# A change to a kernel

A Trainium2 kernel in Tile. Each change is traced through the code before it is run; then its result is given, and at the end why.

## The inputs

From the reference program:

~~~python
D_MODEL = 2048
BATCH = 1
SEQ = 256
DEPTH = 2
MEM_LEN = 256
N_BRANCH = 4
BRANCH_W = 1024
POOL_GROUPS = 4
POOL_WINDOWS = (2, 4, 8, 16)
POOL_GW = BRANCH_W // POOL_GROUPS
MLA_HEADS = 8
Q_LORA = 512
KV_LORA = 512
QK_NOPE = 128
QK_ROPE = 64
QK_HEAD = QK_NOPE + QK_ROPE
V_HEAD = 128
ROPE_THETA = 10000.0
CONV_W = 3
XATTN_HEADS = 4
XATTN_HEAD_DIM = BRANCH_W // XATTN_HEADS
Q_BLOCK = 128
EPS = 1e-6
IN_SPLITS = (BRANCH_W, BRANCH_W, Q_LORA, KV_LORA, QK_ROPE, BRANCH_W, BRANCH_W, BRANCH_W, BRANCH_W, BRANCH_W, BRANCH_W, BRANCH_W, N_BRANCH * D_MODEL)
N_IN = 9 * BRANCH_W + Q_LORA + KV_LORA + QK_ROPE + N_BRANCH * D_MODEL
kernel_name = 'hybrid_gated_pool_mla_conv_memxattn'
_drawn_inputs = setup_inputs
def setup_inputs(seed: int = 0) -> dict:
    key = jax.random.key(seed)
    ks = jax.random.split(key, 24)
    f32 = jnp.float32
    def nrm(k, shape, scale):
        return jax.random.normal(k, shape, f32) * scale
    def gain(k, shape):
        return 1.0 + 0.02 * jax.random.normal(k, shape, f32)
    offs = jax.random.randint(ks[2], (BATCH, 1), 0, 4096, dtype=jnp.int32)
    positions = offs + jnp.arange(SEQ, dtype=jnp.int32)[None, :]
    return {
        'x': nrm(ks[0], (BATCH, SEQ, D_MODEL), 1.0),
        'mem': nrm(ks[1], (BATCH, MEM_LEN, D_MODEL), 1.0),
        'positions': positions,
        'norm_g': gain(ks[3], (DEPTH, D_MODEL)),
        'w_in': nrm(ks[4], (DEPTH, D_MODEL, N_IN), D_MODEL ** -0.5),
        'gate_b': nrm(ks[5], (DEPTH, N_BRANCH * D_MODEL), 0.02),
        'pool_w': nrm(ks[6], (DEPTH, POOL_GROUPS, POOL_GW, POOL_GW), POOL_GW ** -0.5),
        'pool_scale': gain(ks[7], (DEPTH, BRANCH_W)),
        'q_a_norm_g': gain(ks[8], (DEPTH, Q_LORA)),
        'kv_a_norm_g': gain(ks[9], (DEPTH, KV_LORA)),
        'w_uq': nrm(ks[10], (DEPTH, Q_LORA, MLA_HEADS * QK_HEAD), Q_LORA ** -0.5),
        'w_ukv': nrm(ks[11], (DEPTH, KV_LORA, MLA_HEADS * (QK_NOPE + V_HEAD)), KV_LORA ** -0.5),
        'mla_q_norm_g': gain(ks[12], (DEPTH, QK_HEAD)),
        'mla_k_norm_g': gain(ks[13], (DEPTH, QK_HEAD)),
        'conv_w': nrm(ks[14], (DEPTH, CONV_W, BRANCH_W), CONV_W ** -0.5),
        'mem_norm_g': gain(ks[15], (DEPTH, D_MODEL)),
        'w_mem_kv': nrm(ks[16], (DEPTH, D_MODEL, 2 * BRANCH_W), D_MODEL ** -0.5),
        'xattn_q_norm_g': gain(ks[17], (DEPTH, XATTN_HEAD_DIM)),
        'xattn_k_norm_g': gain(ks[18], (DEPTH, XATTN_HEAD_DIM)),
        'w_branch': nrm(ks[19], (DEPTH, N_BRANCH, BRANCH_W, D_MODEL), BRANCH_W ** -0.5),
        'w_out': nrm(ks[20], (DEPTH, D_MODEL, D_MODEL), D_MODEL ** -0.5),
    }
def setup_inputs(seed=0):
    import zlib
    import numpy as np
    out = dict(_drawn_inputs(seed))
    spreads = {}
    factors = {'gate_b': 8.0,
     'pool_scale': 7.44,
     'q_a_norm_g': 8.0,
     'kv_a_norm_g': 8.0,
     'mla_q_norm_g': 8.0,
     'mla_k_norm_g': 8.0,
     'mem_norm_g': 8.0,
     'xattn_q_norm_g': 8.0,
     'xattn_k_norm_g': 8.0}
    for name, (base, spread) in spreads.items():
        noise = np.random.default_rng([zlib.crc32(name.encode()), seed]).standard_normal(out[name].shape)
        drawn = base * np.exp(spread * noise) if base else spread * noise
        out[name] = __import__('jax').numpy.asarray(drawn.astype(out[name].dtype))
    for name, factor in factors.items():
        out[name] = (out[name] * factor).astype(out[name].dtype)
    return out
~~~

## The kernel

This version passes the check below. Parts that the changes do not touch are left out, as marked.

~~~python
import math
from contextlib import ExitStack
import numpy as np
import concourse.bass as bass
import concourse.tile as tile
from concourse import mybir
from concourse._compat import with_exitstack
F32 = mybir.dt.float32
F32R = mybir.dt.float32r
I32 = mybir.dt.int32
AF = mybir.ActivationFunctionType
ALU = mybir.AluOpType
AX = mybir.AxisListType
P = 128
CK = 2
D = 2048
S = 256
DEPTH = 2
KT = D // P
EPS = 1e-6
WINDOWS = (2, 4, 8, 16)
OFF = {
# ... lines 23 to 25 left out
VEC_ROWS = {
# ... lines 27 to 29 left out
NVEC = 76
# ... lines 31 to 33 left out
BRANCH_OF = {"pool": 0, "mla": 1, "conv": 2, "mem": 3}
def shape_consts():
    c = np.zeros((P, NCONST), np.float32)
    c[:, C_ID : C_ID + P] = np.eye(P, dtype=np.float32)
    q = np.arange(P)[:, None]
    k = np.arange(P)[None, :]
    diag = np.where(k <= q, 0.0, -1e30).astype(np.float32)
    c[:, C_MASK : C_MASK + P] = diag
    c[:, C_MASK + 2 * P : C_MASK + 3 * P] = diag
    t = np.arange(16)
    for g, w in enumerate(WINDOWS):
        c[:, C_FIX + 16 * g : C_FIX + 16 * (g + 1)] = (w / np.minimum(t + 1, w)).astype(np.float32)
# ... lines 46 to 51 stand in the diff
        num = 2 ** (e + 60)
        two_pi = 6283185307179586476925286766559005768394338798750211641949889
        frac = (num * 10**60 // two_pi) % 2**60
        f = frac / 2.0**60
        if f > 0.5:
            f -= 1.0
        hi = round(f * 4096) / 4096.0
        parts.append((hi, f - hi))
# ... lines 60 to 76 stand in the diff
    uid = [0]
    def nm(s):
# ... lines 79 to 85 stand in the diff
        return msp.tile([P, 512], F32, tag="ms", name=nm("ms"))
# ... lines 87 to 127 stand in the diff
        return v.rearrange("(o n) -> o n", o=1).broadcast_to([P, v.shape[0]])
    def gcol(vec, name, i):
        c = VEC_ROWS[name][0] + i
        return vec["gt"][:, c : c + 1]
    def rsqrt_mean(ss, n, inv_d):
        w = sp.tile([P, 5, n], F32, tag=f"rs{n}", name=nm("rs"), bufs=12)
        v, y, a, sh, y2 = (w[:, i, :] for i in range(5))
        V.tensor_scalar(v, ss, inv_d, EPS, ALU.mult, ALU.add)
        V.tensor_scalar(sh.bitcast(I32), v.bitcast(I32), 1, None, ALU.logical_shift_right)
        V.tensor_scalar(y.bitcast(I32), sh.bitcast(I32), -1.0, float(0x5F3759DF), ALU.mult, ALU.add)
        for _ in range(3):
            V.scalar_tensor_tensor(a, y, -0.5, y, ALU.mult, ALU.mult)
            V.tensor_tensor(a, a, v, ALU.mult)
            V.scalar_tensor_tensor(y2, a, 1.5, y, ALU.add, ALU.mult)
# ... lines 142 to 152 stand in the diff
        pool = [t2("rt") for _ in range(6)]
        used = [0]
        def w64(s):
            i = used[0]
# ... lines 157 to 159 left out
        for t in range(2):
            V.tensor_scalar(rem[:, t, :], cst[:, C_INV : C_INV + 32], posf[:, t : t + 1], None, ALU.mult)
        def rint(src, scale):
            r = w64("ri")
            V.tensor_scalar(r, src, scale, None, ALU.mult)
            r2 = w64("ri")
# ... lines 166 to 169 left out
        parts = turn_parts()
        s_hi = cp.tile([P, 2, 32], F32, name="s_hi")
        s_lo = cp.tile([P, 2, 32], F32, name="s_lo")
        for n, i in enumerate((2, 1, 0)):
# ... lines 174 to 177 left out
            hi, lo = parts[i]
# ... lines 179 to 203 left out
    def rope(dst, src, nh, tabs):
        w = t2("rp")
        m1, m2 = (w[:, 256 * i : 256 * i + 128 * nh].rearrange("p (t h a b) -> p t h a b", t=2, h=nh, a=2) for i in range(2))
        for t in range(2):
            shp = [P, nh, 2, 32]
            c = tabs["cos"][:, t : t + 1, :].unsqueeze(1).broadcast_to(shp)
            s = tabs["sin"][:, t : t + 1, :].unsqueeze(1).broadcast_to(shp)
            s4 = src[t].rearrange("p h (a b) -> p h a b", a=2)
            V.tensor_tensor(m1[:, t], s4, c, ALU.mult)
            V.tensor_tensor(m2[:, t], s4, s, ALU.mult)
# ... lines 214 to 238 stand in the diff
                    T.matmul(ps[:, t, :n], hh, hi[:, k, :], start=kk == 0, stop=False)
                    T.matmul(ps[:, t, :n], hh, lo[:, k, :], start=False, stop=False)
                    T.matmul(ps[:, t, :n], hl, hi[:, k, :], start=False, stop=kk == kt - 1)
        return ps
# ... lines 243 to 257 stand in the diff
        V.tensor_tensor(dst, ps[:, :, :S], tmp, ALU.add)
    def split(o, src):
        A.copy(o[:, :, 0, :], src)
        V.tensor_tensor(o[:, :, 1, :], src, o[:, :, 0, :].bitcast(F32), ALU.subtract)
    def transposed_operands(src, gname, vec, ntile):
        outs = []
        for f0 in range(0, ntile, 2):
            ps = ms()
            pv = ps.rearrange("p (j s) -> p j s", j=2)
            for j in range(2):
                for t in range(2):
                    T.transpose(pv[:, j, t * P : (t + 1) * P], src[:, t, (f0 + j) * P : (f0 + j + 1) * P], ident)
            o = opnd()
            if gname is None:
                split(o, pv)
            else:
                for j in range(2):
                    g = gcol(vec, gname, f0 + j)
                    A.activation(o[:, j, 0, :], pv[:, j, :], AF.Copy, scale=g)
                    V.scalar_tensor_tensor(
                        o[:, j, 1, :], pv[:, j, :], g, o[:, j, 0, :].bitcast(F32), ALU.mult, ALU.subtract
# ... lines 279 to 341 stand in the diff
                for i in range(2):
                    for t in range(2):
# ... lines 344 to 355 stand in the diff
            A.activation(sg, z[:, sl, :], AF.Sigmoid)
            V.tensor_tensor(z[:, sl, :], z[:, sl, :], sg, ALU.mult)
        return z
    def softmax_rows(src, dst, spans, r, nr):
        n = len(spans)
        w = small(4 * n, "smx").rearrange("p (i n) -> p i n", i=4)
        mx, nb, sm, rec = (w[:, i, :] for i in range(4))
        for i, (a, b) in enumerate(spans):
            V.tensor_reduce(mx[:, i : i + 1], src[:, a:b], AX.X, ALU.max)
        V.scalar_tensor_tensor(nb, mx, -1.0, r, ALU.mult, ALU.mult)
        for i, (a, b) in enumerate(spans):
            A.activation(
                dst[:, a:b], src[:, a:b], AF.Exp, bias=nb[:, i : i + 1], scale=r[:, i : i + 1], accum_out=sm[:, i : i + 1]
            )
# ... lines 370 to 399 stand in the diff
            q = xq[hd // 2]
            f0 = 2 * (hd % 2)
            ps = ms()
            for t in range(2):
                for n in range(2):
                    T.matmul(
                        ps[:, t * S : (t + 1) * S], q[:, f0 + n, t * P : (t + 1) * P], kT[:, 2 * hd + n, :],
                        start=n == 0, stop=n == 1,
                    )
            pb = tp.tile([P, 512], F32, tag="pb", name=nm("pb"), bufs=2)
# ... lines 410 to 426 left out
        return xq
    def gated_out(parts_a, parts_b):
        outs = []
        for a, b in zip(parts_a, parts_b):
            for i in range(2):
                sl = slice(2 * i, 2 * i + 2)
                V.tensor_tensor(a[:, sl, :], a[:, sl, :], b[:, sl, :], ALU.mult)
                o = opnd()
                split(o, a[:, sl, :])
# ... lines 436 to 442 stand in the diff
        r = rsqrt_mean(ss, 2, 1.0 / 512)
        cq = t4("cqn")[:, :1024].rearrange("p (t c) -> p t c", t=2)
# ... lines 445 to 453 stand in the diff
        for t in range(2):
            sumsq(ss[:, t : t + 1], ck[:, t, :512], 512)
            sumsq(kss[:, t : t + 1], ck[:, t, 512:], 64)
        r = rsqrt_mean(ss, 2, 1.0 / 512)
        for t in range(2):
            V.tensor_scalar(ck[:, t, :512], ck[:, t, :512], r[:, t : t + 1], None, ALU.mult)
        ckT = transposed_operands(ck, "kv_a_norm_g", vec, 4)
        krg = t2("krg")[:, :128].rearrange("p (t c) -> p t c", t=2)
        for t in range(2):
            V.tensor_tensor(krg[:, t, :], ck[:, t, 512:], vec["gk"][:, P:], ALU.mult)
# ... lines 464 to 505 stand in the diff
                T.transpose(pt[:, h, t * P : (t + 1) * P], qg[:, t, h, :P], ident)
        A.copy(qT, pt)
        pt = ms().rearrange("p (j s) -> p j s", j=2)
        for h in range(2):
            for t in range(2):
                T.transpose(pt[:, h, t * P : (t + 1) * P], kn[:, t, h, :], ident)
        V.tensor_copy(kT, pt)
        pt = ms().rearrange("p (j s) -> p j s", j=2)
        for i in range(2):
# ... lines 515 to 520 stand in the diff
            rs = slice(64 * h, 64 * (h + 1))
            for t in range(2):
                o = ps[:, 0:P] if t == 0 else ps[:, P : 3 * P]
                nk = P * (t + 1)
                T.matmul(o, qT[:, h, t * P : (t + 1) * P], kT[:, h, :nk], start=True, stop=False)
                T.matmul(o, rT[rs, 0, t * P : (t + 1) * P], rT[rs, 1, :nk], start=False, stop=True)
            sm = tp.tile([P, 512], F32, tag="pb", name=nm("sm"), bufs=2)[:, :384]
            V.tensor_tensor(sm, ps[:, :384], mask, ALU.add)
            softmax_rows(sm, sm, ((0, P), (P, 3 * P)), rqs[:, 2 * h : 2 * h + 2], 2)
# ... lines 530 to 534 left out
            A.copy(pT[:, :384], pp[:, :384])
            po = ms()
            T.matmul(po[:, :S], vt[:, 0, h, :], pT[:, :S], start=True, stop=False)
            T.matmul(po[:, P:S], vt[:, 1, h, :], pT[:, 2 * P : 3 * P], start=False, stop=True)
            yf = t2("yf")[:, :S]
            V.tensor_tensor(yf, po[:, :S], smz[:, (2 * hp + h) % 4, :], ALU.mult)
            A.copy(y[:, h, 0, :], yf)
            V.tensor_tensor(y[:, h, 1, :], yf, y[:, h, 0, :].bitcast(F32), ALU.subtract)
        ys.append(y)
# ... lines 544 to 551 stand in the diff
                nc.gpsimd.memset(v[:, :, :16], 0.0)
                fm_sum(v[:, :, 16:], ps)
                s = v
                sh = 1
                while sh < w:
                    n = t4("ps")[:, :544].rearrange("p (n s) -> p n s", n=2)
                    a = 2 * sh - 1
                    V.tensor_tensor(n[:, :, a:], s[:, :, a:], s[:, :, a - sh : 272 - sh], ALU.add)
                    s = n
                    sh *= 2
                fix = cst[:, C_FIX + 16 * g : C_FIX + 16 * (g + 1)].unsqueeze(1).broadcast_to([P, 2, 16])
                V.tensor_tensor(s[:, :, 16:32], s[:, :, 16:32], fix, ALU.mult)
                V.scalar_tensor_tensor(s[:, :, 16:], s[:, :, 16:], 1.0 / w, v[:, :, 16:], ALU.mult, ALU.subtract)
                o = opnd()
# ... lines 566 to 575 stand in the diff
                for j in range(2):
                    for k in range(2):
                        fm_tile(ps, j, hi, lo, mixed[g], k, 2 * i + k, j * P, k == 0, k == 1)
                y = t2("yp").rearrange("p (n s) -> p n s", n=2)
                fm_sum(y, ps)
                for j in range(2):
                    V.scalar_tensor_tensor(
                        y[:, j, :], y[:, j, :], gcol(vec, "pool_scale", 2 * g + j), sz[:, 2 * i + j, :], ALU.mult, ALU.mult
                    )
                o = opnd()
                split(o, y)
                ys.append(o)
        return ys
    def conv_branch(l, vec, h):
# ... lines 590 to 600 stand in the diff
            y = cc
            for n in range(4):
                w = [gcol(vec, "conv_w", 8 * j + 4 * b + n) for j in range(3)]
                V.tensor_scalar(y[:, n, :], u[:, n, 0:S], w[0], None, ALU.mult)
# ... lines 605 to 615 stand in the diff
        bi = BRANCH_OF[branch]
        mT = []
        for e in range(4):
# ... lines 619 to 629 stand in the diff
            else:
                V.tensor_tensor(g, g, pb, ALU.mult)
                V.tensor_tensor(mg, mg, g, ALU.add)
            if last:
# ... lines 634 to 663 stand in the diff
        y_pool = pool_branch(l, vec, h)
        gates(l, h, y_mem, "mem", merged, False, False)
        y_conv = conv_branch(l, vec, h)
# ... lines 667 to 680 stand in the diff
    import concourse.tile as _tile
# ... lines 682 to 695 stand in the diff
    with _tile.TileContext(nc) as tc:
        tile_hybrid_trunk(tc, *args)
    r = _run(nc, [arrays], core_ids=[0])
    got = tuple(r.results[0][f"out_{i}_dram"] for i in range(len(_OUTS)))
    return got[0]
~~~

## The check

Each version is built for the chip and then run in the instruction-level simulator with its race detector on. The run must end, and the outputs must be finite and agree with the reference within bounds. A version can fail by a data race, a semaphore race, a deadlock, NaN or inf, wrong values, a read of memory that it has not written, or a refusal by the build. The simulator fills memory that was never written with NaN and refuses most reads of bytes that still belong to an earlier tile. Tile gives a tile its slot at its first write; tiles of one tag take their slots in the order in which the code first writes them, while other ready work may be reordered; a deadlock over slots is found when the kernel is built.

## Change 1, to the kernel above

~~~diff
--- before.py
+++ after.py
@@ -46,6 +46,35 @@
     c[:, C_INV : C_INV + 32] = (10000.0 ** (-np.arange(0, 64, 2) / 64.0)).astype(np.float32)
     c[:, C_ONE : C_ONE + 2] = 1.0
     return c
+def weight_plan():
+    plan, off = {}, 0
+    def add(name, c0, n, nk, kt):
+        nonlocal off
+        plan[name, c0] = (off, n, nk, kt)
+        off += P * kt * n
+    def fm(name):
+        for b in range(4):
+            add("in", OFF[name] + 256 * b, 256, 4, KT)
+    for e in range(4):
+        add("mem_kv", 512 * e, 512, 2, KT)
+    add("in", OFF["cq"], 512, 2, KT)
+    for b in range(2):
+        add("in", OFF["ckv"] + 288 * b, 288, 2, KT)
+    fm("xq")
+    for hp in range(4):
+        add("uq", 384 * hp, 384, 2, 4)
+        add("ukv", 512 * hp, 512, 2, 4)
+    for name in ("mz", "xz", "pv", "pz", "cc", "cx", "cb", "cz"):
+        fm(name)
+    for b in range(2):
+        add("pool", 512 * b, 256, 4, 4)
+    for bi in range(4):
+        for e in range(4):
+            add("in", OFF["gate"] + bi * D + 512 * e, 512, 2, KT)
+            add(f"br{bi}", 512 * e, 512, 2, 8)
+    for e in range(4):
+        add("out", 512 * e, 512, 2, KT)
+    return plan, off
 def turn_parts():
     parts = []
     for e in (0, 12, 24):
@@ -60,17 +89,15 @@
     return parts
 @with_exitstack
 def tile_hybrid_trunk(
-    ctx: ExitStack, tc: tile.TileContext, x, mem, positions, norm_g, w_in, gate_b, pool_w, pool_scale,
-    q_a_norm_g, kv_a_norm_g, w_uq, w_ukv, mla_q_norm_g, mla_k_norm_g, conv_w, mem_norm_g, w_mem_kv,
-    xattn_q_norm_g, xattn_k_norm_g, w_branch, w_out, consts, out,
+    ctx: ExitStack, tc: tile.TileContext, x, xT, mem, memT, positions, vectors, mla_g, gate_b, weights, consts, out,
 ):
     nc = tc.nc
     V, A, T = nc.vector, nc.scalar, nc.tensor
     cp = ctx.enter_context(tc.tile_pool(name="cp", bufs=1))
-    big = ctx.enter_context(tc.tile_pool(name="big", bufs=1))
+    big = ctx.enter_context(tc.tile_pool(name="big", bufs=2))
     wp = ctx.enter_context(tc.tile_pool(name="wp", bufs=1))
     op = ctx.enter_context(tc.tile_pool(name="op", bufs=16))
-    tp = ctx.enter_context(tc.tile_pool(name="tp", bufs=5))
+    tp = ctx.enter_context(tc.tile_pool(name="tp", bufs=7))
     sp = ctx.enter_context(tc.tile_pool(name="sp", bufs=4))
     accp = ctx.enter_context(tc.tile_pool(name="accp", bufs=3, space=bass.MemoryType.PSUM))
     msp = ctx.enter_context(tc.tile_pool(name="msp", bufs=2, space=bass.MemoryType.PSUM))
@@ -79,7 +106,7 @@
         uid[0] += 1
         return f"{s}{uid[0]}"
     def t4(s):
-        return tp.tile([P, 1088], F32, tag="t4", name=nm(s))
+        return tp.tile([P, 1152], F32, tag="t4", name=nm(s))
     def acc():
         return accp.tile([P, 2, 512], F32, tag="acc", name=nm("acc"))
     def ms():
@@ -87,41 +114,27 @@
     def small(n, s="sm"):
         return sp.tile([P, n], F32, tag=f"s{n}", name=nm(s), bufs=12)
     def t2(s):
-        return tp.tile([P, 512], F32, tag="t2", name=nm(s), bufs=8)
+        return tp.tile([P, 512], F32, tag="t2", name=nm(s), bufs=7)
     def opnd():
         return op.tile([P, 2, 2, S], F32R, tag="op", name=nm("op"))
     cst = cp.tile([P, NCONST], F32, name="cst")
-    nc.scalar.dma_start(cst, consts)
     ident = cst[:, C_ID : C_ID + P]
     mask = cst[:, C_MASK : C_MASK + 3 * P]
     ones = cst[:, C_ONE : C_ONE + 1]
-    xs = big.tile([P, 2, D], F32, name="xs")
-    xv = x[0].rearrange("(t p) d -> p t d", p=P)
-    for b in range(4):
-        nc.sync.dma_start(xs[:, :, 512 * b : 512 * (b + 1)], xv[:, :, 512 * b : 512 * (b + 1)])
-    vec_aps = {
-        "norm_g": norm_g, "mem_norm_g": mem_norm_g, "pool_scale": pool_scale, "q_a_norm_g": q_a_norm_g,
-        "kv_a_norm_g": kv_a_norm_g, "xattn_q_norm_g": xattn_q_norm_g, "xattn_k_norm_g": xattn_k_norm_g,
-    }
+    plan, _ = weight_plan()
+    x1d = ctx.enter_context(tc.tile_pool(name="dr", bufs=1, space=bass.MemoryType.DRAM)).tile([P, 2, D], F32, name="x1d")
     def load_vectors(l):
-        rows = tp.tile([P, P], F32, tag="vrow", name=nm("vrow"), bufs=1)
-        for name, (r0, n) in VEC_ROWS.items():
-            if name == "conv_w":
-                src = conv_w[l].rearrange("j (r c) -> (j r) c", c=P)
-            else:
-                src = vec_aps[name][l].rearrange("(r c) -> r c", c=P)
-            nc.scalar.dma_start(rows[r0 : r0 + n, :], src)
-        ps = ms()
-        T.transpose(ps[:, :NVEC], rows[:NVEC, :], ident[:NVEC, :NVEC])
         gt = cp.tile([P, NVEC], F32, name=f"gt{l}")
-        V.tensor_copy(gt, ps[:, :NVEC])
+        nc.scalar.dma_start(gt, vectors[l])
+        return gt
+    def derived_vectors(l, gt):
         gx = cp.tile([P, 2], F32, name=f"gx{l}")
         a, b = VEC_ROWS["xattn_q_norm_g"][0], VEC_ROWS["xattn_k_norm_g"][0]
         V.tensor_tensor(gx, gt[:, a : a + 2], gt[:, b : b + 2], ALU.mult)
         gq = cp.tile([P, 192], F32, name=f"gq{l}")
         gk = cp.tile([P, 192], F32, name=f"gk{l}")
-        nc.scalar.dma_start(gq, bcast_rows(mla_q_norm_g[l]))
-        nc.scalar.dma_start(gk, bcast_rows(mla_k_norm_g[l]))
+        nc.sync.dma_start(gq, bcast_rows(mla_g[l, 0]))
+        nc.sync.dma_start(gk, bcast_rows(mla_g[l, 1]))
         V.tensor_tensor(gq[:, :P], gq[:, :P], gk[:, :P], ALU.mult)
         return {"gt": gt, "gx": gx, "gq": gq, "gk": gk}
     def bcast_rows(v):
@@ -142,11 +155,11 @@
             y, y2 = y2, y
         return y
     def sumsq(dst, src, width):
-        j = t2("junk")
+        j = tp.tile([P, 512], F32, tag="junk", name=nm("junk"), bufs=1)
         A.activation(j[:, :width], src, AF.Square, accum_out=dst)
     def rope_tables():
         pos = cp.tile([P, 2], I32, name="pos")
-        nc.scalar.dma_start(pos, positions[0].rearrange("(t p) -> p t", p=P), allow_slow_non_contiguous=True)
+        nc.sync.dma_start(pos, positions[0].rearrange("(t p) -> p t", p=P), allow_slow_non_contiguous=True)
         posf = cp.tile([P, 2], F32, name="posf")
         V.tensor_copy(posf, pos)
         tabs = {}
@@ -214,25 +227,24 @@
         d5 = dst.rearrange("p t h (a b) -> p t h a b", a=2)
         V.tensor_tensor(d5[:, :, :, 0, :], m1[:, :, :, 0, :], m2[:, :, :, 1, :], ALU.subtract)
         V.tensor_tensor(d5[:, :, :, 1, :], m1[:, :, :, 1, :], m2[:, :, :, 0, :], ALU.add)
-    def wchunk(src, nk, n):
-        raw = wp.tile([P, CK * 512], F32, tag="raw", name=nm("raw"), bufs=4)
-        hi = wp.tile([P, CK * 512], F32R, tag="hi", name=nm("hi"), bufs=3)
-        lo = wp.tile([P, CK * 512], F32R, tag="lo", name=nm("lo"), bufs=3)
+    def wchunks(l, name, c0):
+        off, n, nk, kt = plan[name, c0]
         m = nk * n
-        dst = raw[:, :m]
-        nc.sync.dma_start(dst.rearrange("p (k n) -> p k n", n=n), src)
-        A.copy(hi[:, :m], raw[:, :m])
-        V.tensor_tensor(lo[:, :m], raw[:, :m], hi[:, :m].bitcast(F32), ALU.subtract)
-        return hi[:, :m].rearrange("p (k n) -> p k n", n=n), lo[:, :m].rearrange("p (k n) -> p k n", n=n)
-    def wload(w2d, k0, nk, c0, n):
-        return wchunk(w2d[k0 * P : (k0 + nk) * P, c0 : c0 + n].rearrange("(k p) n -> p k n", p=P), nk, n)
-    def tm_block(lhs, w2d, c0, n, kt):
+        for k0 in range(0, kt, nk):
+            raw = wp.tile([P, 1024], F32, tag="raw", name=nm("raw"), bufs=4)
+            hi = wp.tile([P, 1024], F32R, tag="hi", name=nm("hi"), bufs=3)
+            lo = wp.tile([P, 1024], F32R, tag="lo", name=nm("lo"), bufs=3)
+            o = off + P * n * k0
+            nc.sync.dma_start(raw[:, :m], weights[l, o : o + P * m].rearrange("(p m) -> p m", p=P))
+            A.copy(hi[:, :m], raw[:, :m])
+            V.tensor_tensor(lo[:, :m], raw[:, :m], hi[:, :m].bitcast(F32), ALU.subtract)
+            yield k0, nk, kt, n, *(w[:, :m].rearrange("p (k n) -> p k n", n=n) for w in (hi, lo))
+    def tm_block(lhs, l, name, c0):
         ps = acc()
-        for k0 in range(0, kt, CK):
-            hi, lo = wload(w2d, k0, CK, c0, n)
-            for k in range(CK):
+        for k0, nk, kt, n, hi, lo in wchunks(l, name, c0):
+            for k in range(nk):
                 kk = k0 + k
-                o = lhs[kk // 2]
+                o = lhs(kk // 2) if callable(lhs) else lhs[kk // 2]
                 for t in range(2):
                     hh = o[:, kk % 2, 0, t * P : (t + 1) * P]
                     hl = o[:, kk % 2, 1, t * P : (t + 1) * P]
@@ -243,15 +255,14 @@
     def fm_tile(ps, j, hi, lo, o, half, k, n0, first, last):
         T.matmul(ps[:, j, :], hi[:, k, n0 : n0 + P], o[:, half].rearrange("p a s -> p (a s)"), start=first, stop=False)
         T.matmul(ps[:, j, :S], lo[:, k, n0 : n0 + P], o[:, half, 0, :], start=False, stop=last)
-    def fm_block(rhs, w2d, c0, kt):
-        slots = [acc(), acc()]
-        for k0 in range(0, kt, CK):
-            hi, lo = wload(w2d, k0, CK, c0, 512)
-            for nt in range(4):
-                for k in range(CK):
+    def fm_block(rhs, l, name, c0):
+        ps = acc()
+        for k0, nk, kt, n, hi, lo in wchunks(l, name, c0):
+            for j in range(2):
+                for k in range(nk):
                     kk = k0 + k
-                    fm_tile(slots[nt // 2], nt % 2, hi, lo, rhs[kk // 2], kk % 2, k, nt * P, kk == 0, kk == kt - 1)
-        return slots
+                    fm_tile(ps, j, hi, lo, rhs[kk // 2], kk % 2, k, j * P, kk == 0, kk == kt - 1)
+        return ps
     def fm_sum(dst, ps):
         tmp = t2("fmt").rearrange("p (n s) -> p n s", n=2)
         A.copy(tmp, ps[:, :, S:])
@@ -279,63 +290,96 @@
                     )
             outs.append(o)
         return outs
-    def row_rstd(src):
+    def rows_rstd(blocks):
         parts = small(8, "ssp")
-        for b in range(4):
-            for t in range(2):
-                sumsq(parts[:, 4 * t + b : 4 * t + b + 1], src[:, t, 512 * b : 512 * (b + 1)], 512)
+        for b, blk in enumerate(blocks):
+            for t in range(2):
+                sumsq(parts[:, 4 * t + b : 4 * t + b + 1], blk[:, t, :], 512)
         ss = small(2, "ss")
         V.tensor_reduce(ss, parts.rearrange("p (t b) -> p t b", t=2), AX.X, ALU.add)
-        return rsqrt_mean(ss, 2, 1.0 / D)
-    def normed_operands(src, gname, vec, in_place):
-        r = row_rstd(src)
+        r = cp.tile([P, 2], F32, name=nm("rstd"))
+        V.tensor_copy(r, rsqrt_mean(ss, 2, 1.0 / D))
+        return r
+    def load_rows(src, q):
+        sv = src.rearrange("(t p) d -> p t d", p=P)
+        for b in range(4):
+            blk = t4("row")[:, :1024].rearrange("p (t c) -> p t c", t=2)
+            q.dma_start(blk, sv[:, :, 512 * b : 512 * (b + 1)])
+            yield blk
+    def scaled_split(o, j, src, g):
+        A.activation(o[:, j, 0, :], src, AF.Copy, scale=g)
+        V.scalar_tensor_tensor(o[:, j, 1, :], src, g, o[:, j, 0, :].bitcast(F32), ALU.mult, ALU.subtract)
+    def first_operands(vec, r):
+        pr = ms()
+        for t in range(2):
+            T.transpose(pr[:, t * P : (t + 1) * P], r[:, t : t + 1].broadcast_to([P, P]), ident)
+        rb = t2("rb")[:, :S]
+        V.tensor_copy(rb, pr[:, :S])
         outs = []
-        for b in range(4):
-            sl = slice(512 * b, 512 * (b + 1))
-            if in_place:
-                blk = src[:, :, sl]
-            else:
-                blk = t4("nx")[:, :1024].rearrange("p (t c) -> p t c", t=2)
-            V.tensor_scalar(blk[:, 0, :], src[:, 0, sl], r[:, 0:1], None, ALU.mult)
-            A.activation(blk[:, 1, :], src[:, 1, sl], AF.Copy, scale=r[:, 1:2])
+        for f0 in range(0, KT, 4):
+            xt = t4("xt")[:, :1024].rearrange("p (k s) -> p k s", k=4)
+            nc.sync.dma_start(xt, xT[:, f0 : f0 + 4, :])
+            V.tensor_tensor(xt, xt, rb.unsqueeze(1).broadcast_to([P, 4, S]), ALU.mult)
+            for i in (0, 2):
+                o = opnd()
+                for j in range(2):
+                    scaled_split(o, j, xt[:, i + j, :], gcol(vec, "norm_g", f0 + i + j))
+                outs.append(o)
+        return outs
+    def normed_operands(blocks, vec):
+        r = rows_rstd(blocks)
+        outs = []
+        for b, blk in enumerate(blocks):
+            V.tensor_scalar(blk[:, 0, :], blk[:, 0, :], r[:, 0:1], None, ALU.mult)
+            A.activation(blk[:, 1, :], blk[:, 1, :], AF.Copy, scale=r[:, 1:2])
             for f0 in (0, 2):
-                ps = ms()
-                pv = ps.rearrange("p (j s) -> p j s", j=2)
+                pv = ms().rearrange("p (j s) -> p j s", j=2)
                 for j in range(2):
                     for t in range(2):
                         T.transpose(pv[:, j, t * P : (t + 1) * P], blk[:, t, (f0 + j) * P : (f0 + j + 1) * P], ident)
                 o = opnd()
                 for j in range(2):
-                    g = gcol(vec, gname, 4 * b + f0 + j)
-                    A.activation(o[:, j, 0, :], pv[:, j, :], AF.Copy, scale=g)
-                    V.scalar_tensor_tensor(
-                        o[:, j, 1, :], pv[:, j, :], g, o[:, j, 0, :].bitcast(F32), ALU.mult, ALU.subtract
-                    )
+                    scaled_split(o, j, pv[:, j, :], gcol(vec, "norm_g", 4 * b + f0 + j))
                 outs.append(o)
         return outs
-    def mem_operands(vec):
-        m = big.tile([P, 2, D], F32, tag="mm", name=nm("mem"))
-        mv = mem[0].rearrange("(t p) d -> p t d", p=P)
-        for b in range(2):
-            nc.sync.dma_start(m[:, :, 1024 * b : 1024 * (b + 1)], mv[:, :, 1024 * b : 1024 * (b + 1)])
-        return normed_operands(m, "mem_norm_g", vec, True)
-    def mem_kv(l, memn):
+    def mem_operands(gt):
+        made = {}
+        c0 = VEC_ROWS["mem_norm_g"][0]
+        def get(i):
+            if i not in made:
+                f0 = 2 * i
+                mt = t2("mt").rearrange("p (k s) -> p k s", k=2)
+                nc.sync.dma_start(mt, memT[:, f0 : f0 + 2, :])
+                made[i] = opnd()
+                for j in range(2):
+                    scaled_split(made[i], j, mt[:, j, :], gt[:, c0 + f0 + j : c0 + f0 + j + 1])
+            return made[i]
+        return get
+    def mem_kv(l, memn, rmem):
         kv = big.tile([P, 16, S], F32, tag="mm", name=nm("kvm"))
         kT = kv[:, :8, :]
         vv = kv[:, 8:, :].rearrange("p (t c) s -> p t (c s)", t=2)
+        r = rmem
         for j in range(2):
-            ps = tm_block(memn, w_mem_kv[l], 512 * j, 512, KT)
+            ps = tm_block(memn, l, "mem_kv", 512 * j)
+            if r is None:
+                r = rows_rstd(list(load_rows(mem[0], nc.sync)))
             ss = small(4, "ssk")
+            sc = small(4, "ssc")
             for t in range(2):
                 for h in range(2):
                     sumsq(ss[:, 2 * t + h : 2 * t + h + 1], ps[:, t, 256 * h : 256 * (h + 1)], 256)
-            r = rsqrt_mean(ss, 4, 1.0 / 256)
+                tt = slice(2 * t, 2 * t + 2)
+                V.tensor_scalar(ss[:, tt], ss[:, tt], r[:, t : t + 1], r[:, t : t + 1], ALU.mult, ALU.mult)
+            rk = rsqrt_mean(ss, 4, 1.0 / 256)
             kn = t4("kn")[:, :1024].rearrange("p (t c) -> p t c", t=2)
             for t in range(2):
+                tt = slice(2 * t, 2 * t + 2)
+                V.tensor_scalar(sc[:, tt], rk[:, tt], r[:, t : t + 1], None, ALU.mult)
                 for h in range(2):
                     c = 2 * t + h
                     V.tensor_scalar(
-                        kn[:, t, 256 * h : 256 * (h + 1)], ps[:, t, 256 * h : 256 * (h + 1)], r[:, c : c + 1], None, ALU.mult
+                        kn[:, t, 256 * h : 256 * (h + 1)], ps[:, t, 256 * h : 256 * (h + 1)], sc[:, c : c + 1], None, ALU.mult
                     )
             for f0 in (0, 2):
                 pt = ms().rearrange("p (j s) -> p j s", j=2)
@@ -344,12 +388,14 @@
                         T.transpose(pt[:, i, t * P : (t + 1) * P], kn[:, t, (f0 + i) * P : (f0 + i + 1) * P], ident)
                 A.copy(kT[:, 4 * j + f0 : 4 * j + f0 + 2, :], pt)
         for j in range(2):
-            ps = tm_block(memn, w_mem_kv[l], 1024 + 512 * j, 512, KT)
-            A.copy(vv[:, :, 512 * j : 512 * (j + 1)], ps)
-        return kT, vv
-    def silu_block(slots):
+            ps = tm_block(memn, l, "mem_kv", 1024 + 512 * j)
+            for t in range(2):
+                A.activation(vv[:, t, 512 * j : 512 * (j + 1)], ps[:, t, :], AF.Copy, scale=r[:, t : t + 1])
+        return kT, vv, r
+    def silu_block(h, l, c0):
         z = t4("z")[:, :1024].rearrange("p (n s) -> p n s", n=4)
-        for i, ps in enumerate(slots):
+        for i in range(2):
+            ps = fm_block(h, l, "in", c0 + 256 * i)
             sl = slice(2 * i, 2 * i + 2)
             fm_sum(z[:, sl, :], ps)
             sg = t2("sg").rearrange("p (n s) -> p n s", n=2)
@@ -370,30 +416,34 @@
         V.reciprocal(rec, sm)
         for i, (a, b) in enumerate(spans):
             V.tensor_scalar(dst[:, a:b], dst[:, a:b], rec[:, i : i + 1], None, ALU.mult)
-    def xattn(l, vec, h, kT, vv):
+    def xattn_q(l, vec, h):
         xq = []
         rq = []
+        pending = []
+        def finish(sq, q, i):
+            pr = ms()
+            for t in range(2):
+                for n in range(2):
+                    T.matmul(pr[:, t : t + 1], sq[:, n, t * P : (t + 1) * P], ones, start=n == 0, stop=n == 1)
+            r = rsqrt_mean(pr[:, :2], 2, 1.0 / 256)
+            r2 = cp.tile([P, 2], F32, tag="rq", name=nm("rq"), bufs=4)
+            V.tensor_scalar(r2, r, 1.0 / 16, None, ALU.mult)
+            rq.append(r2)
+            for n in range(2):
+                V.tensor_scalar(q[:, 2 * i + n, :], q[:, 2 * i + n, :], vec["gx"][:, n : n + 1], None, ALU.mult)
         for b in range(2):
-            slots = fm_block(h, w_in[l], OFF["xq"] + 512 * b, KT)
             q = t4("xq")[:, :1024].rearrange("p (n s) -> p n s", n=4)
-            for i, ps in enumerate(slots):
+            for i in range(2):
+                ps = fm_block(h, l, "in", OFF["xq"] + 512 * b + 256 * i)
                 sl = slice(2 * i, 2 * i + 2)
                 fm_sum(q[:, sl, :], ps)
                 sq = t2("sq").rearrange("p (n s) -> p n s", n=2)
                 A.activation(sq, q[:, sl, :], AF.Square)
-                pr = ms()
-                for t in range(2):
-                    for n in range(2):
-                        T.matmul(
-                            pr[:, t : t + 1], sq[:, n, t * P : (t + 1) * P], ones, start=n == 0, stop=n == 1
-                        )
-                r = rsqrt_mean(pr[:, :2], 2, 1.0 / 256)
-                r2 = cp.tile([P, 2], F32, tag="rq", name=nm("rq"), bufs=4)
-                V.tensor_scalar(r2, r, 1.0 / 16, None, ALU.mult)
-                rq.append(r2)
-                for n in range(2):
-                    V.tensor_scalar(q[:, 2 * i + n, :], q[:, 2 * i + n, :], vec["gx"][:, n : n + 1], None, ALU.mult)
+                pending.append((sq, q, i))
+                if len(pending) > 1:
+                    finish(*pending.pop(0))
             xq.append(q)
+        finish(*pending.pop(0))
         return xq, rq
     def xattn_heads(xq, rq, kT, vv):
         for hd in range(4):
@@ -436,7 +486,7 @@
                 outs.append(o)
         return outs
     def latents(l, vec, h, tabs):
-        ps = tm_block(h, w_in[l], OFF["cq"], 512, KT)
+        ps = tm_block(h, l, "in", OFF["cq"])
         ss = small(2, "ssq")
         for t in range(2):
             sumsq(ss[:, t : t + 1], ps[:, t, :], 512)
@@ -445,9 +495,9 @@
         V.tensor_scalar(cq[:, 0, :], ps[:, 0, :], r[:, 0:1], None, ALU.mult)
         A.activation(cq[:, 1, :], ps[:, 1, :], AF.Copy, scale=r[:, 1:2])
         cqT = transposed_operands(cq, "q_a_norm_g", vec, 4)
-        ck = tp.tile([P, 2, 576], F32, tag="ck", name=nm("ck"), bufs=1)
+        ck = t4("ck").rearrange("p (t c) -> p t c", t=2)
         for b in range(2):
-            ps = tm_block(h, w_in[l], OFF["ckv"] + 288 * b, 288, KT)
+            ps = tm_block(h, l, "in", OFF["ckv"] + 288 * b)
             A.copy(ck[:, :, 288 * b : 288 * (b + 1)], ps[:, :, :288])
         ss = small(2, "sskv")
         kss = cp.tile([P, 2], F32, tag="kss", name=nm("kss"), bufs=2)
@@ -464,42 +514,43 @@
         krr = cp.tile([P, 2, 1, 64], F32, tag="krr", name=nm("krr"), bufs=2)
         rope(krr, [krg[:, t : t + 1, :] for t in range(2)], 1, tabs)
         return cqT, ckT, krr, kss
-    def mla_pair(l, vec, hp, cqT, ckT, krr, kss, tabs, smz, ys):
-        psq = tm_block(cqT, w_uq[l], 384 * hp, 384, 4)
-        pskv = tm_block(ckT, w_ukv[l], 512 * hp, 512, 4)
+    def mla_project(l, vec, hp, cqT, ckT, krr, kss, tabs, mw):
+        s = hp % 2
+        qT, kT, rT = (mw[:, 1536 * s + 512 * i : 1536 * s + 512 * (i + 1)].rearrange("p (a b) -> p a b", a=2) for i in range(3))
+        vt = mw[:, 3072 + 512 * s : 3584 + 512 * s].rearrange("p (t h c) -> p t h c", t=2, h=2)
+        psq = tm_block(cqT, l, "uq", 384 * hp)
         ssq = small(4, "ssq4")
         ssk = small(4, "ssk4")
-        for t in range(2):
+        qg = t4("qg")[:, :768].rearrange("p (t h c) -> p t h c", t=2, h=2)
+        kn = t2("kn").rearrange("p (t h c) -> p t h c", t=2, h=2)
+        rr = t2("rr").rearrange("p (i t h c) -> p i t h c", i=2, t=2, h=2)
+        for t in range(2):
+            V.tensor_tensor(
+                qg[:, t], psq[:, t, :384].rearrange("p (h c) -> p h c", h=2),
+                vec["gq"].unsqueeze(1).broadcast_to([P, 2, 192]), ALU.mult,
+            )
             for h in range(2):
                 c = 2 * t + h
-                sumsq(ssk[:, c : c + 1], pskv[:, t, 256 * h : 256 * h + P], P)
                 sumsq(ssq[:, c : c + 1], psq[:, t, 192 * h : 192 * (h + 1)], 192)
-        for t in range(2):
+        pskv = tm_block(ckT, l, "ukv", 512 * hp)
+        for t in range(2):
+            pk = pskv[:, t, :].rearrange("p (h c) -> p h c", h=2)
+            V.tensor_copy(kn[:, t], pk[:, :, :P])
+            A.copy(vt[:, t], pk[:, :, P:])
+            for h in range(2):
+                c = 2 * t + h
+                sumsq(ssk[:, c : c + 1], kn[:, t, h, :], P)
             V.tensor_scalar(ssk[:, 2 * t : 2 * t + 2], ssk[:, 2 * t : 2 * t + 2], kss[:, t : t + 1], None, ALU.add)
         rk = rsqrt_mean(ssk, 4, 1.0 / 192)
         rq = rsqrt_mean(ssq, 4, 1.0 / 192)
         rqs = small(4, "rqs")
         V.tensor_scalar(rqs.rearrange("p (h t) -> p t h", h=2), rq.rearrange("p (t h) -> p t h", t=2), 192 ** -0.5, None, ALU.mult)
-        qg = t4("qg")[:, :768].rearrange("p (t h c) -> p t h c", t=2, h=2)
-        for t in range(2):
-            V.tensor_tensor(
-                qg[:, t], psq[:, t, :384].rearrange("p (h c) -> p h c", h=2),
-                vec["gq"].unsqueeze(1).broadcast_to([P, 2, 192]), ALU.mult,
-            )
-        kk = t4("kk")
-        kn = kk[:, :512].rearrange("p (t h c) -> p t h c", t=2, h=2)
-        vt = kk[:, 512:1024].rearrange("p (t h c) -> p t h c", t=2, h=2)
-        rr = t2("rr").rearrange("p (i t h c) -> p i t h c", i=2, t=2, h=2)
-        for t in range(2):
-            pk = pskv[:, t, :].rearrange("p (h c) -> p h c", h=2)
-            A.copy(vt[:, t], pk[:, :, P:])
+        for t in range(2):
             for h in range(2):
                 c = 2 * t + h
-                V.tensor_scalar(kn[:, t, h, :], pk[:, h, :P], rk[:, c : c + 1], None, ALU.mult)
+                V.tensor_scalar(kn[:, t, h, :], kn[:, t, h, :], rk[:, c : c + 1], None, ALU.mult)
                 V.tensor_scalar(rr[:, 1, t, h, :], krr[:, t, 0, :], rk[:, c : c + 1], None, ALU.mult)
         rope(rr[:, 0], [qg[:, t, :, P:] for t in range(2)], 2, tabs)
-        qkr = tp.tile([P, 3, 2, S], F32, tag="qkr", name=nm("qkr"), bufs=1)
-        qT, kT, rT = (qkr[:, i] for i in range(3))
         pt = ms().rearrange("p (j s) -> p j s", j=2)
         for h in range(2):
             for t in range(2):
@@ -515,6 +566,9 @@
             for t in range(2):
                 T.transpose(pt[:, i, t * P : (t + 1) * P], rr[:, i, t].rearrange("p h c -> p (h c)"), ident)
         A.copy(rT, pt)
+        return qT, kT, rT, vt, rqs
+    def mla_attend(hp, state, smz, ys):
+        qT, kT, rT, vt, rqs = state
         y = opnd()
         for h in range(2):
             ps = ms()
@@ -544,8 +598,8 @@
     def pool_branch(l, vec, h):
         mixed = []
         for b in range(2):
-            slots = fm_block(h, w_in[l], OFF["pv"] + 512 * b, KT)
-            for i, ps in enumerate(slots):
+            for i in range(2):
+                ps = fm_block(h, l, "in", OFF["pv"] + 512 * b + 256 * i)
                 g = 2 * b + i
                 w = WINDOWS[g]
                 v = t4("pv")[:, :544].rearrange("p (n s) -> p n s", n=2)
@@ -566,10 +620,9 @@
                 split(o, s[:, :, 16:])
                 mixed.append(o)
         ys = []
-        pw = pool_w[l].rearrange("g (k p) n -> p (g k) n", p=P)
         for b in range(2):
-            hi, lo = wchunk(pw[:, 4 * b : 4 * b + 4, :], 4, 256)
-            sz = silu_block(fm_block(h, w_in[l], OFF["pz"] + 512 * b, KT))
+            sz = silu_block(h, l, OFF["pz"] + 512 * b)
+            (_, _, _, _, hi, lo), = wchunks(l, "pool", 512 * b)
             for i in range(2):
                 g = 2 * b + i
                 ps = acc()
@@ -590,11 +643,13 @@
         ys = []
         for b in range(2):
             cc = t4("cc")[:, :1024].rearrange("p (n s) -> p n s", n=4)
-            for i, ps in enumerate(fm_block(h, w_in[l], OFF["cc"] + 512 * b, KT)):
+            for i in range(2):
+                ps = fm_block(h, l, "in", OFF["cc"] + 512 * b + 256 * i)
                 fm_sum(cc[:, 2 * i : 2 * i + 2, :], ps)
             u = t4("u")[:, :1032].rearrange("p (n s) -> p n s", n=4)
             nc.gpsimd.memset(u[:, :, :2], 0.0)
-            for i, ps in enumerate(fm_block(h, w_in[l], OFF["cx"] + 512 * b, KT)):
+            for i in range(2):
+                ps = fm_block(h, l, "in", OFF["cx"] + 512 * b + 256 * i)
                 sl = slice(2 * i, 2 * i + 2)
                 fm_sum(u[:, sl, 2:], ps)
                 V.tensor_tensor(u[:, sl, 2:], u[:, sl, 2:], cc[:, sl, :], ALU.mult)
@@ -605,11 +660,12 @@
                 V.scalar_tensor_tensor(y[:, n, :], u[:, n, 1 : S + 1], w[1], y[:, n, :], ALU.mult, ALU.add)
                 V.scalar_tensor_tensor(y[:, n, :], u[:, n, 2 : S + 2], w[2], y[:, n, :], ALU.mult, ALU.add)
             bb = t4("cb")[:, :1024].rearrange("p (n s) -> p n s", n=4)
-            for i, ps in enumerate(fm_block(h, w_in[l], OFF["cb"] + 512 * b, KT)):
+            for i in range(2):
+                ps = fm_block(h, l, "in", OFF["cb"] + 512 * b + 256 * i)
                 sl = slice(2 * i, 2 * i + 2)
                 fm_sum(bb[:, sl, :], ps)
                 V.tensor_tensor(y[:, sl, :], y[:, sl, :], bb[:, sl, :], ALU.mult)
-            sz = silu_block(fm_block(h, w_in[l], OFF["cz"] + 512 * b, KT))
+            sz = silu_block(h, l, OFF["cz"] + 512 * b)
             ys += gated_out([y], [sz])
         return ys
     def gates(l, h, ys, branch, merged, first, last):
@@ -619,11 +675,11 @@
             c0 = bi * D + 512 * e
             gb = tp.tile([P, 512], F32, tag="gb", name=nm("gb"), bufs=2)
             nc.sync.dma_start(gb, bcast_rows(gate_b[l, c0 : c0 + 512]))
-            pg = tm_block(h, w_in[l], OFF["gate"] + c0, 512, KT)
+            pg = tm_block(h, l, "in", OFF["gate"] + c0)
             g = t4("g")[:, :1024].rearrange("p (t c) -> p t c", t=2)
             V.tensor_tensor(g, pg, gb.unsqueeze(1).broadcast_to([P, 2, 512]), ALU.add)
             A.activation(g, g, AF.Sigmoid)
-            pb = tm_block(ys, w_branch[l, bi], 512 * e, 512, 8)
+            pb = tm_block(ys, l, f"br{bi}", 512 * e)
             mg = merged[:, :, 512 * e : 512 * (e + 1)]
             if first:
                 V.tensor_tensor(mg, g, pb, ALU.mult)
@@ -634,30 +690,53 @@
                 mT += transposed_operands(mg, None, None, 4)
         return mT
     def out_proj(l, mT):
+        blocks = []
+        xv = x[0].rearrange("(t p) d -> p t d", p=P) if l == 0 else x1d
         for e in range(4):
-            ps = tm_block(mT, w_out[l], 512 * e, 512, KT)
-            xe = xs[:, :, 512 * e : 512 * (e + 1)]
+            sl = slice(512 * e, 512 * (e + 1))
+            xe = t4("xe")[:, :1024].rearrange("p (t c) -> p t c", t=2)
+            nc.sync.dma_start(xe, xv[:, :, sl])
+            ps = tm_block(mT, l, "out", 512 * e)
             V.tensor_tensor(xe, xe, ps, ALU.add)
             if l == DEPTH - 1:
-                nc.sync.dma_start(out[0].rearrange("(t p) d -> p t d", p=P)[:, :, 512 * e : 512 * (e + 1)], xe)
-    vecs = [load_vectors(l) for l in range(DEPTH)]
-    tabs = rope_tables()
-    memn = None
+                nc.sync.dma_start(out[0].rearrange("(t p) d -> p t d", p=P)[:, :, sl], xe)
+            else:
+                nc.sync.dma_start(x1d[:, :, sl], xe)
+            blocks.append(xe)
+        return blocks
+    gts = [load_vectors(0)]
+    memn = mem_operands(gts[0])
+    vecs, tabs, h, rmem, blocks = [], None, None, None, None
     for l in range(DEPTH):
+        if l == 0:
+            kT, vv, rmem = mem_kv(l, memn, None)
+            nc.sync.dma_start(cst, consts)
+            gts.append(load_vectors(1))
+            vecs = [derived_vectors(i, gts[i]) for i in range(DEPTH)]
+            h = first_operands(vecs[0], rows_rstd(list(load_rows(x[0], nc.sync))))
+            tabs = rope_tables()
+        else:
+            h = normed_operands(blocks, vecs[l])
+            kT, vv, rmem = mem_kv(l, memn, rmem)
         vec = vecs[l]
-        h = normed_operands(xs, "norm_g", vec, False)
-        if memn is None:
-            memn = mem_operands(vec)
-        kT, vv = mem_kv(l, memn)
         cqT, ckT, krr, kss = latents(l, vec, h, tabs)
-        xq, rq = xattn(l, vec, h, kT, vv)
-        y_mla = []
-        for half in range(2):
-            smz = silu_block(fm_block(h, w_in[l], OFF["mz"] + 512 * half, KT))
-            for hp in (2 * half, 2 * half + 1):
-                mla_pair(l, vec, hp, cqT, ckT, krr, kss, tabs, smz, y_mla)
+        xq, rq = xattn_q(l, vec, h)
+        mw = big.tile([P, 4096], F32, tag="mm", name=nm("mw"))
+        y_mla, st = [], {}
+        def project(hp):
+            st[hp] = mla_project(l, vec, hp, cqT, ckT, krr, kss, tabs, mw)
+        project(0)
+        project(1)
+        smz = silu_block(h, l, OFF["mz"])
+        mla_attend(0, st[0], smz, y_mla)
+        project(2)
+        mla_attend(1, st[1], smz, y_mla)
+        smz = silu_block(h, l, OFF["mz"] + 512)
+        project(3)
+        mla_attend(2, st[2], smz, y_mla)
+        mla_attend(3, st[3], smz, y_mla)
         o = xattn_heads(xq, rq, kT, vv)
-        sz = [silu_block(fm_block(h, w_in[l], OFF["xz"] + 512 * b, KT)) for b in range(2)]
+        sz = [silu_block(h, l, OFF["xz"] + 512 * b) for b in range(2)]
         y_mem = gated_out(o, sz)
         merged = big.tile([P, 2, D], F32, tag="mm", name=f"merged{l}")
         gates(l, h, y_mla, "mla", merged, True, False)
@@ -667,14 +746,32 @@
         gates(l, h, y_pool, "pool", merged, False, False)
         mT = gates(l, h, y_conv, "conv", merged, False, True)
         if l + 1 < DEPTH:
-            memn = mem_operands(vecs[l + 1])
-        out_proj(l, mT)
-_INS = [
-    "x", "mem", "positions", "norm_g", "w_in", "gate_b", "pool_w", "pool_scale", "q_a_norm_g", "kv_a_norm_g",
-    "w_uq", "w_ukv", "mla_q_norm_g", "mla_k_norm_g", "conv_w", "mem_norm_g", "w_mem_kv", "xattn_q_norm_g",
-    "xattn_k_norm_g", "w_branch", "w_out",
-]
+            memn = mem_operands(gts[l + 1])
+            for i in range(8):
+                memn(i)
+        blocks = out_proj(l, mT)
 _OUTS = [((1, 256, 2048), "float32")]
+def packed_weights(inputs):
+    plan, total = weight_plan()
+    out = np.empty((DEPTH, total), np.float32)
+    for l in range(DEPTH):
+        mats = {
+            "in": inputs["w_in"][l], "mem_kv": inputs["w_mem_kv"][l], "uq": inputs["w_uq"][l], "ukv": inputs["w_ukv"][l],
+            "out": inputs["w_out"][l],
+        }
+        for bi in range(4):
+            mats[f"br{bi}"] = inputs["w_branch"][l, bi]
+        for (name, c0), (off, n, nk, kt) in plan.items():
+            if name == "pool":
+                blk = inputs["pool_w"][l, c0 // 256 : c0 // 256 + 2].reshape(kt * P, n)
+            else:
+                blk = mats[name][:, c0 : c0 + n]
+            blk = blk.reshape(kt // nk, nk, P, n).transpose(0, 2, 1, 3)
+            out[l, off : off + P * kt * n] = blk.reshape(-1)
+    return out
+def packed_vectors(inputs):
+    rows = [np.asarray(inputs[name]).reshape(DEPTH, n, P) for name, (_, n) in VEC_ROWS.items()]
+    return np.ascontiguousarray(np.concatenate(rows, axis=1).transpose(0, 2, 1))
 def kernel(**inputs):
     import numpy as _np
     import concourse.bacc as _bacc
@@ -682,14 +779,20 @@
     from concourse import mybir as _mybir
     from concourse.bass_utils import run_bass_kernel_spmd as _run
     nc = _bacc.Bacc("TRN2", target_bir_lowering=False, num_devices=1)
+    inputs = {k: _np.asarray(v) for k, v in inputs.items()}
+    def columns(a):
+        return a[0].T.reshape(KT, P, S).transpose(1, 0, 2)
+    given = {
+        "x": inputs["x"], "xT": columns(inputs["x"]), "mem": inputs["mem"], "memT": columns(inputs["mem"]),
+        "positions": inputs["positions"], "vectors": packed_vectors(inputs),
+        "mla_g": _np.stack([inputs["mla_q_norm_g"], inputs["mla_k_norm_g"]], axis=1),
+        "gate_b": inputs["gate_b"], "weights": packed_weights(inputs), "consts": shape_consts(),
+    }
     arrays, args = {}, []
-    for name in _INS:
-        a = _np.ascontiguousarray(inputs[name])
+    for name, a in given.items():
+        a = _np.ascontiguousarray(a)
         arrays[f"in_{name}_dram"] = a
         args.append(nc.dram_tensor(f"in_{name}_dram", a.shape, _mybir.dt.from_np(a.dtype), kind="ExternalInput").ap())
-    c = shape_consts()
-    arrays["in_consts_dram"] = c
-    args.append(nc.dram_tensor("in_consts_dram", c.shape, _mybir.dt.from_np(c.dtype), kind="ExternalInput").ap())
     for i, (shape, dtype) in enumerate(_OUTS):
         dt = _mybir.dt.from_np(_np.dtype(dtype))
         args.append(nc.dram_tensor(f"out_{i}_dram", shape, dt, kind="ExternalOutput").ap())
~~~

### Trace

1. Hunks in order.
- `weight_plan`: offsets of packed weight blocks, keyed (name, c0).
- Signature, pools: `big` bufs 1→2, `tp` 5→7; `t4` 1088→1152 wide; `t2` bufs 8→7.
- The `cst` DMA leaves the top; `xs` removed; DRAM tile `x1d`; `gt` loaded directly; `derived_vectors`.
- `sumsq` gets tag "junk"; `pos` moves to the sync queue.
- `wchunks` generator replaces `wchunk`/`wload`; `tm_block` accepts a callable; `fm_block` uses one `acc` for 256 columns.
- `rows_rstd`, `load_rows`, `scaled_split`, `first_operands`, lazy `mem_operands`; `mem_kv` applies the row rstd after the matmul; it still reads `ident`.
- `silu_block`, `xattn_q` (delayed `finish`), `latents` (`ck` in `t4`).
- `mla_pair` split into project/attend, state in `mw` (tag "mm").
- Pool, conv, gates call the new blocks; `out_proj` uses `t4` blocks and `x1d`.
- Main loop reordered; `nc.sync.dma_start(cst, consts)` now follows `mem_kv(l, memn, None)`.
- Host packing of weights, vectors, `xT`, `memT`.

2. Who writes `cst` before its first read? `ident = cst[:, C_ID : C_ID + P]`. The old write `nc.scalar.dma_start(cst, consts)` stood directly after the `tile()` call and is removed. The only write in the new code is in the main loop:
`kT, vv, rmem = mem_kv(l, memn, None)` then `nc.sync.dma_start(cst, consts)`.
Inside `mem_kv`, trip j=0: `tm_block` (no `cst`), `rows_rstd` (no `cst`; `rsqrt_mean` uses immediates), `kn` scaled, then `for f0 in (0, 2)` runs `T.transpose(pt[:, i, t * P : (t + 1) * P], kn[:, t, ...], ident)`. That line is printed as unchanged context. At f0=0, i=0, t=0 TensorE reads 128×128 floats of `cst`, and no instruction traced so far has written `cst`. All 16 transposes of layer 0's `mem_kv` (2 j × 2 f0 × 2 i × 2 t) precede the DMA in program order.

3. Can anything else order the DMA first? Dependencies are traced from program order: the transposes have no earlier writer to wait on, and the later DMA is a write after their reads, so it is placed behind them. Nothing before the loop touches `cst`: `load_vectors(0)` writes `gt0` only, `mem_operands` returns a closure. A tile gets its slot at its first write, which here comes after the reads. The transposes therefore read `ident` bytes that `cst` has never written, on every schedule. This is a read of unwritten memory. Whether the build itself objects to a tile read before its first write is not printed, and the Trainium skill does not say.

4. Earlier reads in layer 0. `get(i)`: `mt` written by DMA from `memT[:, f0:f0+2, :]` (2×256 = 512 floats per partition, fits `t2`), `gt0` written by its DMA, `made[i]` hi half written by `A.activation` before `scalar_tensor_tensor` reads it. `kk // 2` runs 0..7, eight operands. `load_rows` writes four `t4` blocks of 1024 floats before `sumsq`. These reads all have writers, so step 2 is the first bad read.

5. Plan keys. `silu_block` asks ("in", OFF["mz"]+256i) and +512+256i: b=0..3 of `fm("mz")`. `mem_kv` asks 0, 512, 1024, 1536: e=0..3. Pool keys 0, 512; host slices `pool_w[l, 0:2]` and `[2:4]`, reshaped 512×256, k index = 2·(g in pair)+k, matching `2 * i + k`. Chunk sizes m: 4×256=1024, 2×512=1024, 2×288=576, 2×384=768, all ≤1024. Chunk offset `off + P*n*k0` equals chunk index × P·nk·n; the host transpose (chunk, p, k, n) matches `(p m)` then `(k n)`. The OFF table is left out.

6. Memory-norm algebra. True row = r·ps. `ss` is multiplied by r twice, giving the sum of squares of r·ps; `sc = rk·r`; `kn = ps·sc`; V rows scaled by `r[:, t]`. Partitions of `ps` are memory tokens, as are those of `r`. `rmem` does not depend on the layer, and `r` is a uniquely named `cp` tile, so its reuse at l=1 is sound.

7. `first_operands`: `r[:, t:t+1].broadcast_to([P, P])` transposed puts token rstd along the free axis. The operand has a zero step in a later dim, staying on its partition; whether TensorE accepts a zero step, the Trainium skill does not say. It reads `ident` after the DMA, so that read has a writer. This remains an open build risk.

8. Tag "mm", bufs=2. Order: `kv`0, `mw`0, `merged0`, `kv`1, ... `merged0` is first written in `gates` after `xattn_heads` and all attends, so both slots can free. `kv`1 is written while `merged0` has been consumed into `mT`. No cycle appears. `mw` set s is rewritten by project(2) after attend(0), project(3) after attend(1); `st[1]` uses set 1 while project(2) writes set 0. Columns end at 3584+512=4096.

9. Tag "t4", bufs=7. At project(0): `xq`×2 live, `qg`; `ck`, `cq` consumed. At xattn: `xq`×2, `sz`×2. At `out_proj`: four `xe` live until `normed_operands`, then `kn`. Peak stays under 7. Tag "op", 16 slots of 4 KiB: layer 0 `memn` 8 plus `h` 8 = 16, with `memn` freed after `mem_kv`. At the end: `mT` 8, `memn` 8, `h` freed after the last gate matmul; then layer 1 `h` 8 after `mT` is consumed. The `op` count is unchanged from the passing order there.

10. SBUF per partition, KiB: mm 2×16=32; raw/hi/lo 10×4=40; op 64; t4 7×4.5=31.5; t2 14; junk 2; pb 4; pT 4; gb 4: 195.5. `cp` and `sp` add to this; NCONST and the rope tables are left out, so the total cannot be formed. Against the old version: removed xs 16, ck 4.5, qkr 6, vrow 0.5, t2 2; added mm 16, t4 31.5−21.25=10.25, junk 2. Net about −0.75 KiB, so no growth.

11. PSUM. `acc` 3×2 banks plus `ms` 2 banks, unchanged. `fm_block` j=0,1 occupy separate banks, each started once at `kk == 0`. In `mla_project`, `V.tensor_copy` and `A.copy` read one bank of `pskv`; Tile serialises same-bank pairs of two engines within a tile. Pool hi/lo chunk is now loaded after `silu_block`, so it holds no slot across it.

12. `x1d`: four DMA writes at l=0, read by DMA at l=1 through a tracked DRAM tile; `xe` is scaled in place only after its store, a tracked write-after-read.

13. Weighing. The certain fault is step 2: layer 0's `mem_kv` transposes read `ident` before `cst` has any writer, on every schedule. A build refusal (step 3, step 7) would come earlier but rests on unseen builder behaviour. NaN in `kT` would follow only if the read were let through. The forecast is a failure by a read of never-written memory at the first `T.transpose` in `mem_kv`.

Verdict before the run: it reads memory that it has not written, or goes out of bounds (chance of passing: 4 in 100).

### Result

The version read memory that it had not written, or went out of bounds.

~~~text
RuntimeError: Attempt to read data for sbuf tensor cst_79 (id: 6) accessed memory that's uninitialized
~~~

## Trying a fix

Step 2 found this fault: `cst_79` in the message is the tile `cst`, read through `ident` by the transposes in `mem_kv` before its only DMA. A repair can put that write before the `mem_kv` call; the moved DMA then also precedes every other read.

~~~diff
--- before.py
+++ after.py
@@ -710,6 +710,6 @@
     for l in range(DEPTH):
         if l == 0:
+            nc.sync.dma_start(cst, consts)
             kT, vv, rmem = mem_kv(l, memn, None)
-            nc.sync.dma_start(cst, consts)
             gts.append(load_vectors(1))
             vecs = [derived_vectors(i, gts[i]) for i in range(DEPTH)]
~~~

The DMA now writes all of `cst` before `mem_kv` traces its first transpose, so each transpose waits for it. No tile or byte is added. What remains is what the first error hid in the simulator, such as the zero-step transpose input in `first_operands`. The slot counts fit, since the failing version got through the build, so a pass is likely. Chance of passing: 82 in 100.

The patched version passed the check.

The run confirms that `cst` has its writer ahead of every read, and that the build and simulator accept the rest of the change; no chip ran it. The patch cures the fault. It gives up the late place of the constants load, which now stands on the sync queue ahead of layer 0's first weight chunk. The old place, on `nc.scalar` directly after the `tile()` call, would by the same rule also mend it (not run).

## Why change 1 failed

The rule comes from the code order and the check: of the writes, a read waits only on those traced before it, and most reads of unwritten memory are refused, this one among them. Before the change, `nc.scalar.dma_start(cst, consts)` directly after the `tile()` call protected the same transposes. A chip would be harmed too (not run): the Trainium skill, "TensorE: Matmul & The Clock Gate", describes a transpose as a matmul against an identity operand, so stale bytes there would corrupt layer 0's `kT`.

The trace in hindsight. Step 2 decided it, with step 3 closing the ordering question; the count of 16 transposes holds. The failing run also settles the doubt at the end of step 3: the build let the early read through, and the simulator refused it. The patched version keeps the zero-step broadcast of step 7 and `bufs=7` of step 9, so the build and simulator accept both. Steps 5 and 10 rested in part on left-out lines (OFF, NCONST).

To carry over. When a change moves the DMA that fills a constants tile later in program order, list every view of that tile (such as `ident`) and check that no instruction traced before the DMA reads one, in a called function or in the code around it.
